# A change to a kernel

A Trainium2 kernel in raw Bass. Each change is traced through the code before it is run; then its result is given, and at the end why.

## The inputs

From the reference program:

~~~python
D_MODEL = 1024
BATCH = 1
SEQ = 512
DEPTH = 2
DEC_BATCH = 8
DEC_SEQ = 4
PAST_LEN = 2048
PAGE_SIZE = 128
N_MIXERS = 2
N_ATTN_LAYERS = (DEPTH + 1) // 2
N_CONV_LAYERS = DEPTH // 2
HEAD_DIM = 64
N_HEADS = D_MODEL // HEAD_DIM
N_KV_HEADS = 4
GQA_GROUP = N_HEADS // N_KV_HEADS
WINDOW = 128
BLOCK = WINDOW
WIN_BUF = min(WINDOW, PAST_LEN)
CONV_WIDTH = 31
D_CONV = D_MODEL
N_GROUPS = 4
EXPERTS_PER_GROUP = 8
N_EXPERTS = N_GROUPS * EXPERTS_PER_GROUP
TOP_K_IN_GROUP = 2
D_EXPERT = D_MODEL // 4
EPS = 1e-6
NEG_INF = -1e30
kernel_name = 'hybrid_swa_sink_conformer_hmoe_step'
_drawn_inputs = setup_inputs
def setup_inputs(seed: int = 0) -> dict:
    key = jax.random.key(seed)
    ks = jax.random.split(key, 32)
    f32 = jnp.float32
    def nrm(k, shape, scale):
        return jax.random.normal(k, shape, f32) * scale
    qkv_out = (N_HEADS + 2 * N_KV_HEADS) * HEAD_DIM
    return {
        'x_prompt': nrm(ks[0], (BATCH, SEQ, D_MODEL), 1.0),
        'x_sample': nrm(ks[1], (DEC_BATCH, DEC_SEQ, D_MODEL), 1.0),
        'cache_k': nrm(ks[2], (N_ATTN_LAYERS, DEC_BATCH, WIN_BUF, N_KV_HEADS, HEAD_DIM), 1.0),
        'cache_v': nrm(ks[3], (N_ATTN_LAYERS, DEC_BATCH, WIN_BUF, N_KV_HEADS, HEAD_DIM), 1.0),
        'state_conv': nrm(ks[4], (N_CONV_LAYERS, DEC_BATCH, CONV_WIDTH - 1, D_CONV), 1.0),
        'w_qkv': nrm(ks[5], (N_ATTN_LAYERS, D_MODEL, qkv_out), D_MODEL ** -0.5),
        'w_o': nrm(ks[6], (N_ATTN_LAYERS, N_HEADS * HEAD_DIM, D_MODEL), (N_HEADS * HEAD_DIM) ** -0.5),
        'attn_sinks': nrm(ks[7], (N_ATTN_LAYERS, N_HEADS), 0.5),
        'w_pw1': nrm(ks[8], (N_CONV_LAYERS, D_MODEL, 2 * D_CONV), D_MODEL ** -0.5),
        'b_pw1': nrm(ks[9], (N_CONV_LAYERS, 2 * D_CONV), 0.02),
        'w_dw': nrm(ks[10], (N_CONV_LAYERS, CONV_WIDTH, D_CONV), CONV_WIDTH ** -0.5),
        'b_dw': nrm(ks[11], (N_CONV_LAYERS, D_CONV), 0.02),
        'conv_ln_g': 1.0 + nrm(ks[12], (N_CONV_LAYERS, D_CONV), 0.02),
        'conv_ln_b': nrm(ks[13], (N_CONV_LAYERS, D_CONV), 0.02),
        'w_pw2': nrm(ks[14], (N_CONV_LAYERS, D_CONV, D_MODEL), D_CONV ** -0.5),
        'b_pw2': nrm(ks[15], (N_CONV_LAYERS, D_MODEL), 0.02),
        'norm_mix_g': 1.0 + nrm(ks[16], (DEPTH, D_MODEL), 0.02),
        'norm_ffn_g': 1.0 + nrm(ks[17], (DEPTH, D_MODEL), 0.02),
        'w_group_router': nrm(ks[18], (DEPTH, D_MODEL, N_GROUPS), D_MODEL ** -0.5),
        'b_group_router': nrm(ks[19], (DEPTH, N_GROUPS), 0.01),
        'w_expert_router': nrm(ks[20], (DEPTH, D_MODEL, N_EXPERTS), D_MODEL ** -0.5),
        'b_expert_router': nrm(ks[21], (DEPTH, N_EXPERTS), 0.01),
        'w_gate': nrm(ks[22], (DEPTH, N_EXPERTS, D_MODEL, D_EXPERT), D_MODEL ** -0.5),
        'w_up': nrm(ks[23], (DEPTH, N_EXPERTS, D_MODEL, D_EXPERT), D_MODEL ** -0.5),
        'w_down': nrm(ks[24], (DEPTH, N_EXPERTS, D_EXPERT, D_MODEL), D_EXPERT ** -0.5),
        'final_norm_g': 1.0 + nrm(ks[25], (D_MODEL,), 0.02),
    }
def setup_inputs(seed=0):
    import zlib
    import numpy as np
    out = dict(_drawn_inputs(seed))
    spreads = {}
    factors = {}
    for name, (base, spread) in spreads.items():
        noise = np.random.default_rng([zlib.crc32(name.encode()), seed]).standard_normal(out[name].shape)
        drawn = base * np.exp(spread * noise) if base else spread * noise
        out[name] = jnp.asarray(drawn.astype(out[name].dtype))
    for name, factor in factors.items():
        out[name] = (out[name] * factor).astype(out[name].dtype)
    return out
~~~

## The kernel

This version passes the check below. Parts that the changes do not touch are left out, as marked.

~~~python
from contextlib import ExitStack
import numpy as np
import concourse.bass as bass
from concourse import mybir
from concourse.alu_op_type import AluOpType as ALU
F32 = mybir.dt.float32
F32R = mybir.dt.float32r
I32 = mybir.dt.int32
U32 = mybir.dt.uint32
ACT = mybir.ActivationFunctionType
AX_X = mybir.AxisListType.X
ds = bass.ds
P = 128
D = 1024
KT = D // P
NP, NB, NQ = 512, 8, 4
NS = NB * NQ
T = NP + NS
TH = T // 2
NT = 5
H, HKV, DH = 16, 4, 64
G4 = H // HKV
WIN = 128
CW = 31
HIST = CW - 1
SEG = HIST + NQ
UW = HIST + NP + NB * SEG
NG, EG, NE = 4, 8, 32
NR = NG + NE
F = 256
CAP = 64
# ... lines 32 to 44 left out
END_TAPS = 10
assert ACT_TAPS % 4 == 0
def rows_of(t):
    return P if t < 4 else NS
class Steps:
# ... lines 50 to 53 left out
    def done(self, ins):
        ins.then_inc(self.sem, 1)
        self.n += 1
# ... lines 57 to 66 left out
def hybrid_step(nc, x_prompt, x_sample, cache_k, cache_v, state_conv, w_qkv, w_o, attn_sinks,
# ... lines 68 to 72 left out
    def sb(name, shape, dt=F32):
        return ctx.enter_context(nc.sbuf_tensor(name, shape, dt))
# ... lines 75 to 82 left out
    with ctx:
        ps = ctx.enter_context(nc.psum_tensor("ps", [P, 8, 512], F32))
        x_T = sb("x_T", [P, KT, T])
        at = {}
        at["h_T"] = nc.sbuf_base
        h_T = sb("h_T", [P, KT, T])
        at["ring"] = nc.sbuf_base
        ring = sb("ring", [P, 3, 6144])
        wring = sb("wring", [P, 2, KT, P])
        at["A"] = nc.sbuf_base
        areaA = sb("areaA", [P, KT * T])
        at["B"] = nc.sbuf_base
        areaB = sb("areaB", [P, KT * UW])
        at["C"] = nc.sbuf_base
        areaC = sb("areaC", [P, KT * T])
        at["S"] = nc.sbuf_base
        areaS = sb("areaS", [P, 5120])
# ... lines 100 to 106 stand in the diff
        attn_cols = sb("attn_cols", [P, 144])
        rstd_row = sb("rstd_row", [P, T])
        v_rows = sb("v_rows", [P, NT, 256])
        idx = sb("idx", [P, 12], U32)
        half_col = small[:, 150:151]
        h_rows = nc.dram_tensor("h_rows", [T, D], F32, kind="Internal").ap()
# ... lines 113 to 115 left out
        def halves(name, shape, area, first=0):
            return nc.alloc_sbuf_tensor_at(name, shape, F32R, offset=at[area] + 4 * first)
        w_halves_C = halves("w_halves_C", [P, 2, 2, KT, P], "C")
        w_halves_A = halves("w_halves_A", [P, 2, 2, KT, P], "A")
        back_operand = (halves("x_high", [P, KT, T], "h_T")[:, :, :], halves("x_low", [P, KT, T], "B", 2048)[:, :, :])
        h_flat = h_T[:, :, :].rearrange("p k t -> p (k t)")
        c_T = areaA[:, :].rearrange("p (k t) -> p k t", t=T)
        state_rows = areaA[0:4 * HIST, 0:2048].rearrange("p (i n) -> p i n", i=2)
        eps_col = small[:, 0:1]
        alibi = areaB[:, 0:H * 256].rearrange("p (h s) -> p h s", h=H)
# ... lines 126 to 130 left out
        NK = WIN + NS
# ... lines 132 to 135 left out
        half = lambda a: a.rearrange("p (c t) -> p c t", c=2)
# ... lines 137 to 146 left out
        def first_columns(sp, name, w, at):
            columns_landed[name] = [nc.alloc_semaphore(f"{name}_weights_landed{s}") for s in range(2)]
            for s in range(2):
                sp.dma_start(wring[:, s], columns(w, at[s])).then_inc(columns_landed[name][s], 16)
        gateup_landed, down_landed = {}, {}
        route_landed = {}
        b_rows = small[:, 84:84 + NR]
# ... lines 154 to 161 left out
        def attention_stage():
# ... lines 163 to 212 left out
            squared, rooted, inverted, diag_ready = sem("mix_squared"), sem("mix_rooted"), sem("mix_inverted"), sem("mix_diag_ready")
# ... lines 214 to 258 left out
            with nc.Block() as block:
                @block.sync
                def _(sp):
                    for t in range(NT):
                        src = x_prompt2[t * P:(t + 1) * P, :] if t < 4 else x_sample2
                        sp.dma_start(x_in[0:rows_of(t), t, :], src).then_inc(x_landed[t], 16)
# ... lines 265 to 292 left out
                    sp.dma_start(w_route[:, :, 0:NG], w_group_router[0].rearrange("(k p) g -> p k g", p=P)).then_inc(route_landed[0], 16)
                    sp.dma_start(w_route[:, :, NG:NR], w_expert_router[0].rearrange("(k p) g -> p k g", p=P)).then_inc(route_landed[0], 16)
                    sp.dma_start(b_rows[:, 0:NG], b_group_router[0:1, :].to_broadcast([P, NG])).then_inc(route_landed[0], 16)
                    sp.dma_start(b_rows[:, NG:NR], b_expert_router[0:1, :].to_broadcast([P, NE])).then_inc(route_landed[0], 16)
# ... lines 297 to 308 left out
                @block.gpsimd
                def _(gp):
                    c = Steps(gp, const_step)
                    c.done(gp.memset(ident[:, :], 0.0))
# ... lines 313 to 319 stand in the diff
                    c.done(gp.memset(small[0:CAP, 150:151], 0.0))
                    c.done(gp.affine_select(ident[:, :], ident[:, :], [[-1, P]], ALU.not_equal, 1.0,
                                            base=0, channel_multiplier=1))
                    c.link(gp.affine_select(before[:, :], ones[:, :], [[1, P]], ALU.is_gt, 0.0,
                                            base=0, channel_multiplier=-1))
                    gp.wait_ge(v_ready, 1)
                    a = Steps(gp, tables)
                    a.link(gp.iota(dist, [[-1, 2 * P]], base=WIN, channel_multiplier=1,
                                   allow_small_or_imprecise_dtypes=True))
                    a.link(gp.affine_select(dist, dist, [[-1, 2 * P]], ALU.is_ge, HIDE, base=WIN, channel_multiplier=1))
                    a.link(gp.affine_select(dist, dist, [[1, 2 * P]], ALU.is_gt, HIDE, base=0, channel_multiplier=-1))
                    for h in range(H):
                        a.done(gp.tensor_scalar(alibi[:, h, :], dist, -8.0 * 2.0 ** (-8.0 * (h + 1) / H), None, ALU.mult))
                    d = Steps(gp, masks)
                    d.done(gp.iota(s_dist[:, 0:WIN], [[-1, WIN]], base=WIN, channel_multiplier=0,
                                   allow_small_or_imprecise_dtypes=True))
                    d.done(gp.iota(s_dist[:, WIN:NK], [[0, NB], [-1, NQ]], base=0, channel_multiplier=0,
# ... lines 337 to 341 left out
                    d.done(gp.tensor_scalar(hidden[:, 0:WIN], s_dist[:, 0:WIN], float(WIN), HIDE, ALU.is_ge, ALU.mult))
                    d.link(gp.tensor_scalar(hidden[:, WIN:NK], s_dist[:, WIN:NK], 0.0, HIDE, ALU.is_lt, ALU.mult))
                    d.link(gp.tensor_tensor(s_dist, s_dist, hidden, ALU.add))
                    d.done(gp.tensor_copy(s_bias[:, :, 0:WIN], s_dist[:, 0:WIN].unsqueeze(1).to_broadcast([P, NB, WIN])))
                    d.link(gp.tensor_copy(s_bias[:, :, WIN:NK], s_dist[:, WIN:NK].unsqueeze(1).to_broadcast([P, NB, NS])))
                    for t in range(NQ):
                        view = s_bias[:, :, WIN:NK].rearrange("p b (c t) -> p b c t", t=NQ)[:, :, :, t]
                        d.done(gp.affine_select(view, view, [[1, NB], [-1, NB]], ALU.is_equal, HIDE,
                                                base=0, channel_multiplier=0))
# ... lines 351 to 354 left out
                def _(pe):
# ... lines 356 to 428 left out
                    def score(j, hf):
# ... lines 430 to 434 left out
                        for n in (2 * hf, 2 * hf + 1):
                            for a in range(2):
                                lo = DH * a
# ... lines 438 to 440 left out
                    def turn(j, n):
                        pe.wait_ge(normed, 4 * j + n + 1)
                        after(pe, probs_kept, 4 * j + n - 1)
                        for a in range(2):
                            for c in halves_of(n):
                                mm = pe.transpose(turned_bank(n)[:, a, c, :], probs[:, j % 2, n, a, c * P:(c + 1) * P], ident[:, :])
                        mm.then_inc(probs_turned, 1)
# ... lines 448 to 459 left out
                    def sample_scores():
                        pe.wait_ge(q_kept, 8)
                        pe.wait_ge(k_kept, 2)
                        for b in range(NB):
                            for new in range(2):
                                for g in range(HKV):
                                    lo, m = DH * (g % 2), g // 2
                                    q = s_q_new[lo:lo + DH, b].rearrange("p k t -> p (k t)")
                                    keys = k_T[lo:lo + DH, m, NP:T] if new else s_keys_T[lo:lo + DH, b, m, :]
                                    at = slice(WIN, NK) if new else slice(0, WIN)
# ... lines 470 to 566 left out
                def _(act):
                    rows = [(V_MIX, norm_mix_g), (V_FFN, norm_ffn_g), (V_BA, b_pw1.rearrange("l (a n) -> (l a) n", a=2)),
                            (V_BDW, b_dw), (V_LNG, conv_ln_g), (V_LNB, conv_ln_b), (V_BPW2, b_pw2), (V_DW, w_dw[0])]
                    for at, src in rows:
                        act.dma_start(vals[at:at + src.shape[0], :], src).then_inc(vals_landed, 16)
                    def take(t):
                        r, b = rows_of(t), 2 * (t % 3)
                        act.wait_ge(x_turned, t + 1)
                        nc.scalar.activation(x_T[:, :, t * P:t * P + r],
                                             ps[:, b:b + 2, :].rearrange("p b (k t) -> p (b k) t", t=P)[:, :, 0:r],
                                             ACT.Copy).then_inc(x_kept, 1)
                    def x_highs(t):
                        r = rows_of(t)
                        act.wait_ge(x_gain_done, t + 1)
                        nc.scalar.activation(x_high[:, :, t * P:t * P + r], x_gained[:, t % 2, :, 0:r], ACT.Copy).then_inc(x_high_done, 1)
                    def high(i):
# ... lines 583 to 585 left out
                        nc.scalar.activation(w[:, s, 0], wring[:, s], ACT.Copy).then_inc(w_high[s], 1)
# ... lines 587 to 595 left out
                    nc.scalar.activation(v_halves[:, 0], w_v, ACT.Copy).then_inc(v_high, 1)
# ... lines 597 to 604 left out
                    nc.scalar.activation(rstd_row[:, 0:NP], ps[:, 6, :], ACT.Copy).then_inc(rstd_kept, 1)
                    nc.scalar.activation(rstd_row[:, NP:T], ps[:, 7, 0:NS], ACT.Copy).then_inc(rstd_kept, 1)
# ... lines 607 to 615 left out
                    for r in range(4):
                        act.wait_ge(keys_turned, r + 1)
                        nc.scalar.activation(s_keys_T[:, 2 * r:2 * r + 2].rearrange("p b m s -> p (b m s)"), ps[:, 6 + r % 2, :],
                                             ACT.Copy).then_inc(keys_kept, 1)
# ... lines 620 to 632 left out
                    def keep(j, n):
# ... lines 634 to 637 left out
                        nc.scalar.activation(p_T[:, i % 3, :, c:2, :], turned_bank(n)[:, :, c:2, :], ACT.Copy).then_inc(probs_kept, 1)
                    def keep_out_high(j):
                        act.wait_ge(mixed, 4 * j + 4)
                        nc.scalar.activation(o_high[:, j, 0:NP], ps[:, 6, :], ACT.Copy).then_inc(o_high_done, 1)
# ... lines 642 to 667 left out
                    nc.scalar.activation(s_p_T.rearrange("p b r -> p (b r)"), ps[:, 2:4, :].rearrange("p c n -> p (c n)"),
                                         ACT.Copy).then_inc(s_kept, 1)
                    act.wait_ge(s_o_kept, HKV)
                    nc.scalar.activation(o_high[:, :, NP:T], s_o, ACT.Copy).then_inc(s_o_high, 1)
                    for n in range(KT):
# ... lines 673 to 677 left out
                        nc.scalar.activation(sq[:, n % 2, :], x_T[:, n, :], ACT.Square).then_inc(x_squared, 1)
                @block.vector
                def _(v):
# ... lines 681 to 683 left out
                    def gain(t):
# ... lines 685 to 687 left out
                        v.tensor_tensor(x_gained[:, t % 2, :, 0:r], x_T[:, :, t * P:t * P + r],
                                        chan[:, :, V_MIX:V_MIX + 1].to_broadcast([P, KT, r]), ALU.mult).then_inc(x_gain_done, 1)
                    def x_lows(t):
                        r = rows_of(t)
                        v.wait_ge(x_high_done, t + 1)
                        at = slice(t * P, t * P + r)
# ... lines 694 to 710 left out
                    v.reciprocal(rstd_cols, rstd_cols).then_inc(inverted, 1)
                    v.wait_ge(inverted, 1)
# ... lines 713 to 723 left out
                    def keep_q(j):
# ... lines 725 to 727 left out
                        v.tensor_tensor(half(q_T[:, j % 2, :]), ps[:, 0:2, 0:TH], half(rstd_row[:, :]), ALU.mult).then_inc(norm_step, 1)
                        v.wait_ge(norm_step, j + 1)
                        v.tensor_copy(s_q_new[:, :, j, :], q_T[:, j % 2, NP:T].rearrange("p (b t) -> p b t", b=NB)).then_inc(q_kept, 1)
# ... lines 731 to 810 left out
                    for a in range(2):
                        v.tensor_tensor(o_twice[:, :, a, :], ps[:, 7, :].rearrange("p (b d) -> p b d", d=DH),
                                        s_inv.unsqueeze(2).to_broadcast([P, NB, DH]), ALU.mult).then_inc(s_normed, 1)
                    v.wait_ge(s_o_turned, 1)
                    spread_out = ps[:, 2:4, :].rearrange("p c (b r) -> p (c b) r", r=P)
                    for g in range(HKV):
                        lo, m = DH * (g % 2), g // 2
# ... lines 818 to 821 left out
                    v.tensor_tensor(o_low[:, :, NP:T], s_o, o_high[:, :, NP:T].bitcast(F32), ALU.subtract).then_inc(s_o_ready, 1)
# ... lines 823 to 832 left out
        std, rstd = areaS[:, 0:T], areaS[:, T:2 * T]
        def norm_stage(name, prefetch=None):
            sq = areaS[:, 2 * T:4 * T].rearrange("p (b t) -> p b t", b=2)
            squared, used, rooted = sem(name + "_squared"), sem(name + "_used"), sem(name + "_rooted")
            with nc.Block() as block:
# ... lines 838 to 842 left out
                def _(act):
                    for k in range(KT):
                        if k >= 2:
                            act.wait_ge(used, k - 1)
                        nc.scalar.activation(sq[:, k % 2, :], x_T[:, k, :], ACT.Square).then_inc(squared, 1)
# ... lines 848 to 870 left out
        class Columns:
# ... lines 872 to 878 left out
            def high(self, act, s, n):
                act.wait_ge(self.landed[s], self.step * n + self.step)
                after(act, self.projected[s], n)
                nc.scalar.activation(self.w[:, s, 0], wring[:, s], ACT.Copy).then_inc(self.high_ready[s], 1)
# ... lines 883 to 885 left out
            def x_high(self, source, k):
                nc.scalar.activation(self.x[0][:, k, :], source[:, k, :], ACT.Copy).then_inc(self.x_high_ready, 1)
# ... lines 888 to 911 left out
        def project_back_stage(name, w, w_halves, operand, norm, offset, l, rows_stored, stores):
# ... lines 913 to 918 left out
            inverted, scaled, out = sem(f"{name}_inverted"), sem(f"{name}_scaled"), sem(f"{name}_operand_ready")
            route_landed[l], route_scaled[l] = sem(f"route_weights_landed{l}"), sem(f"route_weights_scaled{l}")
            with nc.Block() as block:
                @block.sync
                def _(sp):
                    sp.dma_start(w_route[:, :, 0:NG], w_group_router[l].rearrange("(k p) g -> p k g", p=P)).then_inc(route_landed[l], 16)
                    sp.dma_start(w_route[:, :, NG:NR], w_expert_router[l].rearrange("(k p) g -> p k g", p=P)).then_inc(route_landed[l], 16)
                    sp.dma_start(b_rows[:, 0:NG], b_group_router[l:l + 1, :].to_broadcast([P, NG])).then_inc(route_landed[l], 16)
                    sp.dma_start(b_rows[:, NG:NR], b_expert_router[l:l + 1, :].to_broadcast([P, NE])).then_inc(route_landed[l], 16)
# ... lines 928 to 940 left out
                def _(pe):
# ... lines 942 to 949 left out
                    def turn(n):
                        for s in range(2):
                            pe.wait_ge(added[s], n)
                            cols.multiply(pe, s, n)
                            sums(2 * n + s - 2, s, isinstance(n, int) and n == 1 and s == 0, False)
# ... lines 955 to 960 left out
                def _(v):
                    if norm:
                        v.reciprocal(ln_std, ln_std).then_inc(inverted, 1)
                    if norm:
                        v.wait_ge(inverted, 1)
# ... lines 966 to 1008 left out
        def conv_stage():
# ... lines 1010 to 1017 left out
            inverted, scaled = sem("mix1_inverted"), sem("mix1_scaled")
# ... lines 1019 to 1035 left out
            with nc.Block() as block:
# ... lines 1037 to 1046 left out
                def _(pe):
# ... lines 1048 to 1061 left out
                    def taps(k, b, early, final=False):
# ... lines 1063 to 1070 left out
                        if final:
                            pe.wait_ge(end_diag_ready, END_TAPS)
                            for j in range(END_TAPS):
                                at = CW - END_TAPS + j
# ... lines 1075 to 1103 left out
                def _(act):
# ... lines 1105 to 1135 left out
                    for j in range(END_TAPS):
                        at = V_DW + CW - END_TAPS + j
                        nc.scalar.activation(end_diag[:, j, :], ident[:, :], ACT.Copy, scale=chan[:, 7, at:at + 1]).then_inc(end_diag_ready, 1)
                    multiply(7, False)
                @block.vector
                def _(v):
                    v.reciprocal(rstd, std).then_inc(inverted, 1)
                    v.wait_ge(inverted, 1)
# ... lines 1144 to 1231 left out
        def layernorm_stage():
# ... lines 1233 to 1242 left out
            with nc.Block() as block:
                @block.tensor
                def _(pe):
# ... lines 1246 to 1251 left out
                    for k in range(KT):
                        pe.wait_ge(squared, k + 1)
                        for c in range(2):
                            mm = pe.matmul(ps[:, 2 + c, 0:TH], ones[:, :], sq[:, k % 2, c * TH:(c + 1) * TH],
# ... lines 1256 to 1258 left out
                def _(v):
                    v.tensor_copy(fresh_T.rearrange("p k (b t) -> p k b t", b=NB), u_seg[:, :, :, HIST:SEG]).then_inc(fresh_ready, 1)
                    for k in range(KT):
                        v.scalar_tensor_tensor(half(c_T[:, k, :]), ps[:, 0:2, 0:TH], -1.0 / D, half(c_T[:, k, :]),
# ... lines 1263 to 1274 left out
                def _(act):
# ... lines 1276 to 1281 left out
                    nc.scalar.activation(half(ln_std), ps[:, 2:4, 0:TH], ACT.Sqrt, scale=1.0 / D, bias=eps_col).then_inc(rooted, 1)
                    act.wait_ge(rooted, 1)
        area_route = areaS[:, :]
        off = [0]
        def part(n):
            off[0] += n
            return area_route[:, off[0] - n:off[0]]
        logits = part(NT * (NG + NE)).rearrange("p (t e) -> p t e", t=NT)
        picked = [part(NT * NE).rearrange("p (t e) -> p t e", t=NT) for _ in range(2)]
# ... lines 1291 to 1297 stand in the diff
        g_exp, g_hot, g_rev = part(NT * NG).rearrange("p (t g) -> p t g", t=NT), part(NT * NG).rearrange("p (t g) -> p t g", t=NT), part(NE)
        counts, over, fullest_hot, most, spill, fullest = part(NE), part(2 * NE), part(NE), part(1), part(1), part(1)
        spill_int, fullest_int = part(1).bitcast(I32), part(1).bitcast(I32)
        assert off[0] <= 5120, off[0]
        final_gain, final_gain_landed = areaC[:, 3 * D:4 * D], nc.alloc_semaphore("final_gain_landed")
        rows_in = areaC[:, 0:RING * HALF].rearrange("p (s n) -> p s n", s=RING)
        rows_T = areaB[:, 0:2048].rearrange("p (s j r) -> p s j r", s=RING, j=4)
        rows_out = areaB[:, 2048:4096].rearrange("p (s n) -> p s n", s=RING)
        gateup = areaB[:, 4096:5120].rearrange("p (s f) -> p s f", s=RING)
        gated = areaB[:, 5120:5632].rearrange("p (s k r) -> p s k r", s=RING, k=2)
# ... lines 1308 to 1315 stand in the diff
            steps.link(v.scalar_tensor_tensor(pairs, number, -1.0, fars, ALU.add, ALU.add))
            steps.link(v.tensor_scalar(fars, pairs, float(T), -float(T), ALU.is_ge, ALU.mult))
            steps.link(v.tensor_tensor(toks, pairs, fars, ALU.add))
            steps.link(v.tensor_scalar(toks, toks, 2.0, half_col, ALU.mult, ALU.add))
            steps.link(v.tensor_scalar(pairs, pairs, 2.0, half_col, ALU.mult, ALU.add))
        TABLE_STEPS = 6
        table = lambda bank: ps[:, bank, 256:256 + NE]
        def make_table(v, steps, match_ready, table_made, n):
# ... lines 1324 to 1333 stand in the diff
            rstd = small[:, 124:124 + NT]
# ... lines 1335 to 1341 stand in the diff
            dif_ready, choice_ready, ranked = sem(f"route_dif_ready{l}"), sem(f"choice_ready{l}"), sem(f"ranked{l}")
            match_ready, table_made = sem(f"match_ready{l}"), sem(f"table_made{l}")
            h_stored = [sem(f"h_rows_stored{l}{b}") for b in range(3)]
            h_banks = (4, 6, 0)
            std_cols = ps[:, 3, 300:300 + NT]
            route_rows = ps[:, 2, 0:NT * NR].rearrange("p (t e) -> p t e", t=NT)
            rank_cols, count_cols = ps[:, 3, 0:NT * NE], ps[:, 3, NT * NE:(NT + 1) * NE]
            with nc.Block() as block:
                @block.sync
                def _(sp):
                    load_gateup(sp, l, 3, 3)
                    load_down(sp, l, 3, 3)
                    for t in range(NT):
                        r = rows_of(t)
# ... lines 1356 to 1359 left out
                @block.gpsimd
                def _(gp):
                    gp.iota(pair_no, [[T, 2], [P, NT]], base=1, channel_multiplier=1,
                            allow_small_or_imprecise_dtypes=True).then_inc(filled, 1)
                    gp.iota(g_rev, [[-1, NE]], base=NE, channel_multiplier=0,
                            allow_small_or_imprecise_dtypes=True).then_inc(filled, 1)
                    gp.memset(logits, 0.0).then_inc(filled, 1)
                    gp.memset(rows_in, 0.0).then_inc(filled, 1)
                    gp.wait_ge(filled, 4)
                @block.tensor
                def _(pe):
# ... lines 1371 to 1378 stand in the diff
                        r = rows_of(t)
                        mm = pe.matmul(std_cols[0:r, t:t + 1], std[0:1, t * P:t * P + r], ones[0:1, 0:1], start=True, stop=True)
                    mm.then_inc(std_turned, 1)
                    def turn(t):
                        r, b = rows_of(t), h_banks[t % 3]
                        if t >= 3:
                            pe.wait_ge(h_scaled, t - 2)
                        for k in range(KT):
# ... lines 1387 to 1411 stand in the diff
                    def keep(t):
                        r, b = rows_of(t), h_banks[t % 3]
                        act.wait_ge(turned, t + 1)
                        if t >= 3:
                            act.wait_ge(h_stored[t % 3], 16)
                        by_part = ps[0:r, b:b + 2, :].rearrange("p c n -> p (c n)").rearrange("t (p k) -> t k p", k=KT)
# ... lines 1418 to 1424 stand in the diff
                    act.wait_ge(dif_ready, 1)
                    nc.scalar.activation(g_exp, g_exp, ACT.Exp).then_inc(exped, 1)
                    nc.scalar.activation(tie, tie, ACT.Exp).then_inc(exped, 1)
                    keep(4)
                @block.vector
                def _(v):
                    s = Steps(v, step)
                    wide = lambda a, n: a.unsqueeze(2).to_broadcast([P, NT, n])
                    rev = lambda n: g_rev[:, NE - n:NE].unsqueeze(1).to_broadcast([P, NT, n])
                    for k in range(KT):
                        v.tensor_scalar(h_T[:, k, :], x_T[:, k, :], chan[:, k, V_FFN + l:V_FFN + l + 1], None,
                                        ALU.mult).then_inc(gained, 1)
                    v.wait_ge(std_turned, 1)
                    v.reciprocal(rstd[:, 0:4], std_cols[:, 0:4]).then_inc(inverted, 1)
                    v.reciprocal(rstd[0:NS, 4:5], std_cols[0:NS, 4:5]).then_inc(inverted, 1)
                    v.wait_ge(inverted, 2)
                    v.wait_ge(logits_done, 1)
                    v.wait_ge(filled, 3)
                    for t in range(NT):
                        r = rows_of(t)
                        s.done(v.scalar_tensor_tensor(logits[0:r, t, :], route_rows[0:r, t, :], rstd[0:r, t:t + 1], b_rows[0:r, :],
                                                      ALU.mult, ALU.add))
                    s.wait()
                    group, expert = logits[:, :, 0:NG], logits[:, :, NG:NG + NE]
                    s.link(v.tensor_reduce(g_top, group, AX_X, ALU.max))
                    s.link(v.tensor_tensor(g_hot, group, wide(g_top, NG), ALU.is_equal))
                    s.link(v.tensor_tensor(g_hot, g_hot, rev(NG), ALU.mult))
                    s.link(v.tensor_reduce(tie, g_hot, AX_X, ALU.max))
                    s.link(v.tensor_tensor(g_hot, g_hot, wide(tie, NG), ALU.is_equal))
                    s.link(v.tensor_tensor(g_exp, group, wide(g_top, NG), ALU.subtract))
                    by_group = lambda a: a.rearrange("p t (g e) -> p (t g) e", g=NG)
                    g_flat = g_hot.rearrange("p t g -> p (t g)").unsqueeze(2).to_broadcast([P, NT * NG, EG])
                    s.link(v.tensor_scalar(by_group(hot), g_flat, -1.0, -LOW, ALU.add, ALU.mult))
                    s.link(v.tensor_copy(taken, expert))
                    s.link(v.tensor_tensor(by_group(taken), by_group(taken), g_flat, ALU.mult))
                    s.link(v.tensor_tensor(taken, taken, hot, ALU.add))
                    for c, top in enumerate((e_top, e_next)):
                        s.link(v.tensor_reduce(top, taken, AX_X, ALU.max))
                        s.link(v.tensor_tensor(hot, taken, wide(top, NE), ALU.is_equal))
                        s.link(v.tensor_tensor(hot, hot, rev(NE), ALU.mult))
                        s.link(v.tensor_reduce(tie, hot, AX_X, ALU.max))
                        s.link(v.tensor_tensor(picked[c], hot, wide(tie, NE), ALU.is_equal))
                        if c == 0:
                            s.link(v.scalar_tensor_tensor(taken, picked[0], LOW, taken, ALU.mult, ALU.add))
                    for c in range(2):
                        s.done(v.memset(picked[c][32:64, 4, :], 0.0))
                        s.done(v.memset(picked[c][64:P, 4, :], 0.0))
                    s.wait()
                    v.tensor_tensor(taken, picked[0], picked[1], ALU.add).then_inc(choice_ready, 1)
                    v.tensor_tensor(tie, e_next, e_top, ALU.subtract).then_inc(dif_ready, 1)
                    for c in range(2):
                        s.link(v.tensor_tensor(tagged[c], picked[c], wide(pair_no[:, c * NT:(c + 1) * NT], NE), ALU.mult))
# ... lines 1477 to 1483 left out
                    ranks = rank_cols.rearrange("p (t e) -> p t e", t=NT)
                    for c in range(2):
                        s.link(v.tensor_tensor(hot, picked[c], ranks, ALU.mult))
# ... lines 1487 to 1495 left out
        def expert_stage(l):
# ... lines 1497 to 1504 left out
            next_step, next_match, next_table = sem(f"next_step{l}"), sem(f"next_match_ready{l}"), sem(f"next_table_made{l}")
# ... lines 1506 to 1549 left out
            def fill_idx(gp, s, e, sem_, of, at):
                gp.tensor_copy(idx[:, at + s:at + s + 1], of[:, ds(e, 1)]).then_inc(sem_, 1)
# ... lines 1552 to 1559 left out
            with nc.Block() as block:
                @block.sync
                def _(sp):
                    if l == 1:
                        sp.dma_start(final_gain, final_norm_g.rearrange("(a n) -> a n", a=1).to_broadcast([P, D])).then_inc(final_gain_landed, 16)
# ... lines 1565 to 1579 left out
                def _(gp):
# ... lines 1581 to 1597 left out
                    turns = (NE - AHEAD - RING) // RING
# ... lines 1599 to 1611 left out
                def _(pe):
                    def turn(x):
                        pe.wait_ge(gathered[x.s], 16 * x.q + 16)
                        after(pe, turned_kept, x.e - 1)
                        turn_rows(pe, x.s, x.odd).then_inc(turned, 1)
# ... lines 1617 to 1625 left out
                    def step(x, first, final):
                        if not final:
                            turn(x.shift(1))
                        if not first:
                            hidden(x.shift(-1))
                        pe.wait_ge(turned_kept, x.e + 1)
                        pe.wait_ge(gateup_landed[l][x.s], 32 * x.q + 32)
# ... lines 1633 to 1640 stand in the diff
                    everywhere(pe, step)
                    hidden(Nth(0, last))
                    out(Nth(0, last))
                @block.scalar
# ... lines 1645 to 1665 left out
                def _(v):
# ... lines 1667 to 1678 left out
                    def next_rows():
# ... lines 1680 to 1692 left out
                        v.wait_ge(next_table, 1)
# ... lines 1694 to 1703 left out
        def overflow_stage(l, turn_rows, gate_and_up, turn_hidden, down, keep_turned, keep_gateup, silu_gate, times_up, keep_out,
                           fill_idx, gather, scatter):
            names = ("idle match_ready table_made table_ready table_step landed idx_ready gathered turned turned_kept gateup_done "
                     "gateup_kept hid_turned silued hid_kept down_done out_kept scattered").split()
            o = {n: sem(f"more_{n}{l}") for n in names}
            with nc.Block() as block:
                def over(eng, body, before_round=None, before=None):
                    spilled = eng.value_load(spill_int[0:1, 0:1], min_val=0, max_val=2 * NE)
                    with eng.If(spilled > 1):
                        if before:
                            before()
                        with eng.Fori(0, CHUNKS - 1) as j:
                            if before_round:
                                before_round(j)
                            with eng.Fori(0, NE) as e:
                                body(e, NE * j + e, j)
# ... lines 1720 to 1727 left out
                def _(gp):
# ... lines 1729 to 1736 left out
                        gp.wait_ge(o["scattered"], 16 * n + 16)
                        gp.sem_inc(o["idle"], 1)
                    over(gp, body, before=lambda: gp.sem_inc(o["idle"], 1))
# ... lines 1740 to 1747 stand in the diff
                        pe.wait_ge(o["turned_kept"], n + 1)
                        pe.wait_ge(o["landed"], 48 * n + 48)
                        gate_and_up(pe, 0, 0).then_inc(o["gateup_done"], 1)
# ... lines 1751 to 1767 left out
                def _(v):
                    def table_of(j):
                        v.wait_ge(o["idle"], NE * j + 1)
                        s = Steps(v, o["table_step"], (TABLE_STEPS + 1) * j)
                        s.link(v.tensor_scalar(rank, rank, -float(CAP), None, ALU.add))
                        make_table(v, s, o["match_ready"], o["table_made"], j)
# ... lines 1774 to 1780 left out
        def combine_stage(l):
# ... lines 1782 to 1787 left out
            ssq, rstd = small[:, 140:145], small[:, 145:150]
# ... lines 1789 to 1841 left out
            def to_outputs():
                diag_ready, turned, summed = sem("weights_diag_ready"), sem("x_rows_turned"), sem("final_summed")
                squared, rooted, inverted = sem("final_squared"), sem("final_rooted"), sem("final_inverted")
                y_ready, y_stored = sem("y_ready"), sem("y_stored")
                with nc.Block() as block:
# ... lines 1847 to 1882 left out
                    def _(v):
# ... lines 1884 to 1888 left out
                        def finish(t):
                            r = rows_of(t)
                            v.wait_ge(rooted, t + 1)
                            v.reciprocal(rstd[0:r, t:t + 1], rstd[0:r, t:t + 1]).then_inc(inverted, 1)
                            v.wait_ge(inverted, t + 1)
                            v.scalar_tensor_tensor(pairs[0:r, t, 1, :], x_rows[0:r, t, :], rstd[0:r, t:t + 1], final_gain[0:r, :],
                                                   ALU.mult, ALU.mult).then_inc(y_ready, 1)
                        for t in range(NT):
                            v.tensor_scalar(diag[:, t, :], ident[:, :], weight[:, t:t + 1], None, ALU.mult).then_inc(diag_ready, 1)
# ... lines 1898 to 1945 left out
~~~

## The check

Each version is built for the chip and then run in the instruction-level simulator with its race detector on. The run must end, and the outputs must be finite and agree with the reference within bounds. A version can fail by a data race, a semaphore race, a deadlock, NaN or inf, wrong values, a read of memory that it has not written, or a refusal by the build. The simulator fills memory that was never written with NaN and refuses most reads of bytes that still belong to an earlier tile. The race detector takes semaphore waits and drains, with what follows from them, as order. Queue order serves between TensorE's matmuls and transposes, except in the row-tile case below; on another engine it does not order a compute instruction's write after an earlier compute instruction's read, whatever the distance. It also counts as data races, when nothing orders them, two engines on one PSUM bank and 32-partition quadrant, reads included; two matmuls from different row tiles of one tiling mode into one bank and quadrant; and two Pool instructions in which different Q7 cores both read or both write the same 16 partitions, the cores being counted from each operand's start partition. A wait on an engine's compute instruction covers its earlier compute instructions. Most reads of SBUF or PSUM bytes last written under another tensor's name are refused, padding included.

## Change 1, to the kernel above

~~~diff
--- before.py
+++ after.py
@@ -100,7 +100,7 @@
         ident = sb("ident", [P, P])
         ones = sb("ones", [P, P])
         before = sb("before", [P, P])
-        slot_no = sb("slot_no", [P, P])
+        slot_no = sb("slot_no", [P, CAP])
         chan = sb("chan", [P, KT, NV])
         w_route = sb("w_route", [P, KT, NG + NE])
         small = sb("small", [P, 160])
@@ -313,7 +313,7 @@
                     c.done(gp.memset(ones[:, :], 1.0))
                     c.done(gp.memset(eps_col, EPS))
                     c.done(gp.memset(ssq, 1.0))
-                    c.done(gp.iota(slot_no[:, :].rearrange("p (a s) -> p a s", a=2), [[0, 2], [1, CAP]], base=0, channel_multiplier=0,
+                    c.done(gp.iota(slot_no[:, :], [[1, CAP]], base=0, channel_multiplier=0,
                                    allow_small_or_imprecise_dtypes=True))
                     c.done(gp.memset(half_col, 1.0))
                     c.wait()
@@ -1291,7 +1291,7 @@
         tagged = [part(NT * NE).rearrange("p (t e) -> p t e", t=NT) for _ in range(2)]
         taken = part(NT * NE).rearrange("p (t e) -> p t e", t=NT)
         hot = part(NT * NE).rearrange("p (t e) -> p t e", t=NT)
-        match = part(2 * NT * P).rearrange("p (c s) -> p c s", s=P)
+        match = part(2 * NT * CAP).rearrange("p (c s) -> p c s", s=CAP)
         far, tok_of, pair_of = part(NE), part(NCH), part(NCH)
         pair_no, rank, rank_next, weight = part(2 * NT), part(2 * NT), part(2 * NT), part(2 * NT)
         g_top, g_sum, e_top, e_next, tie = part(NT), part(NT), part(NT), part(NT), part(NT)
@@ -1308,8 +1308,7 @@
         hid_T = areaB[:, 5632:6144].rearrange("p (s k r) -> p s k r", s=RING, k=2)
         def match_slots(v, ranks, match_ready):
             for c in range(2 * NT):
-                m = v.tensor_scalar(match[:, c, :], slot_no[:, :], ranks[:, c:c + 1], None, ALU.is_equal)
-            m.then_inc(match_ready, 1)
+                v.tensor_scalar(match[:, c, :], slot_no[:, :], ranks[:, c:c + 1], None, ALU.is_equal).then_inc(match_ready, 1)
         def half_row_numbers(v, steps, number, n, at):
             fars, pairs, toks = far[:, 0:n], pair_of[:, at:at + n], tok_of[:, at:at + n]
             steps.link(v.tensor_scalar(fars, number, 0.0, FAR, ALU.is_equal, ALU.mult))
@@ -1324,10 +1323,12 @@
             match_slots(v, rank, match_ready)
             v.wait_ge(table_made, n + 1)
             half_row_numbers(v, steps, table(3), NE, 0)
-        def table_matmuls(pe, table_made, bank):
+        def table_matmuls(pe, match_ready, j, table_made, bank):
             for c in range(2 * NT):
-                mm = pe.matmul(table(bank), match[:, c, :], tagged[c // NT][:, c % NT, :],
-                               start=(c == 0), stop=(c == 2 * NT - 1))
+                pe.wait_ge(match_ready, 2 * NT * j + c + 1)
+                for a in range(2):
+                    mm = pe.matmul(table(bank)[a * CAP:(a + 1) * CAP, :], match[:, c, :], tagged[c // NT][:, c % NT, :],
+                                   start=(c == 0), stop=(c == 2 * NT - 1))
             mm.then_inc(table_made, 1)
         def route_stage(l):
             std = areaB[:, 0:T]
@@ -1335,7 +1336,7 @@
             std_turned, inverted, gained = sem(f"std_turned{l}"), sem(f"rstd_ready{l}"), sem(f"x_gained{l}")
             h_scaled = sem(f"h_rows_scaled{l}")
             h_out = areaB[:, 2048:2048 + 3 * D].rearrange("p (b n) -> p b n", b=3)
-            logits_T = areaB[0:NR, 5120:5120 + T]
+            logits_T = areaB[:, 5120:5120 + T - 256]
             rooted, logits_T_done, logits_T_kept = sem(f"rooted{l}"), sem(f"logits_T_done{l}"), sem(f"logits_T_kept{l}")
             logits_done, turned = sem(f"logits_done{l}"), sem(f"x_turned{l}")
             filled, step, exped = sem(f"route_filled{l}"), sem(f"route_step{l}"), sem(f"route_exped{l}")
@@ -1371,8 +1372,8 @@
                     pe.wait_ge(route_scaled[l], 1)
                     for k in range(KT):
                         for c in range(2):
-                            mm = pe.matmul(ps[0:NR, c, 0:TH], w_route[:, k, :], x_T[:, k, c * TH:(c + 1) * TH],
-                                           start=(k == 0), stop=(k == KT - 1))
+                            mm = pe.matmul(ps[64 * c:64 * c + NR, 0, 0:(256, T - 256)[c]], w_route[:, k, :],
+                                           x_T[:, k, (0, 256)[c]:(256, T)[c]], start=(k == 0), stop=(k == KT - 1))
                     mm.then_inc(logits_T_done, 1)
                     pe.wait_ge(rooted, 1)
                     for t in range(NT):
@@ -1387,25 +1388,21 @@
                             mm = pe.transpose(ps[0:r, b + k // 4, (k % 4) * P:(k % 4 + 1) * P],
                                               h_T[:, k, t * P:t * P + r], ident[:, :])
                         mm.then_inc(turned, 1)
+                    pe.wait_ge(logits_T_kept, 2)
+                    for t in range(NT):
+                        r, lo, at = rows_of(t), 64 * (t // 2 > 0), (t - 2 * (t // 2 > 0)) * P
+                        mm = pe.transpose(route_rows[0:r, t, :], logits_T[lo:lo + NR, at:at + r], ident[lo:lo + NR, lo:lo + NR])
+                    mm.then_inc(logits_done, 1)
                     pe.wait_ge(gained, KT)
-                    turn(0)
-                    pe.wait_ge(logits_T_kept, 1)
                     for t in range(NT):
-                        r = rows_of(t)
-                        mm = pe.transpose(route_rows[0:r, t, :], logits_T[:, t * P:t * P + r], ident[0:NR, 0:NR])
-                    mm.then_inc(logits_done, 1)
-                    for t in range(1, NT):
                         turn(t)
                     pe.wait_ge(choice_ready, 1)
-                    for t in range(NT):
-                        out = rank_cols[:, t * NE:(t + 1) * NE]
-                        for u in range(t + 1):
-                            pe.matmul(out, (before if u == t else ones)[:, :], taken[:, u, :], start=(u == 0), stop=(u == t))
+                    pe.matmul(rank_cols, before[:, :], taken.rearrange("p t e -> p (t e)"), start=True, stop=False)
                     for u in range(NT):
-                        mm = pe.matmul(count_cols, ones[:, :], taken[:, u, :], start=(u == 0), stop=(u == NT - 1))
+                        mm = pe.matmul(ps[:, 3, (u + 1) * NE:(NT + 1) * NE].rearrange("p (t e) -> p t e", e=NE), ones[:, :],
+                                       taken[:, u:u + 1, :].to_broadcast([P, NT - u, NE]), start=False, stop=(u == NT - 1))
                     mm.then_inc(ranked, 1)
-                    pe.wait_ge(match_ready, 1)
-                    table_matmuls(pe, table_made, 3)
+                    table_matmuls(pe, match_ready, 0, table_made, 3)
                 @block.scalar
                 def _(act):
                     nc.scalar.activation(half(std), ps[:, 6:8, 0:TH], ACT.Sqrt, scale=1.0 / D, bias=eps_col).then_inc(rooted, 1)
@@ -1418,7 +1415,8 @@
                         nc.scalar.activation(h_out[0:r, t % 3, :].rearrange("t (k p) -> t k p", k=KT), by_part,
                                              ACT.Copy, scale=rstd[0:r, t:t + 1]).then_inc(h_scaled, 1)
                     act.wait_ge(logits_T_done, 1)
-                    nc.scalar.activation(half(logits_T), ps[0:NR, 0:2, 0:TH], ACT.Copy).then_inc(logits_T_kept, 1)
+                    nc.scalar.activation(logits_T[0:NR, 0:256], ps[0:NR, 0, 0:256], ACT.Copy).then_inc(logits_T_kept, 1)
+                    nc.scalar.activation(logits_T[64:64 + NR, :], ps[64:64 + NR, 0, 0:T - 256], ACT.Copy).then_inc(logits_T_kept, 1)
                     act.wait_ge(inverted, 2)
                     for t in range(4):
                         keep(t)
@@ -1633,8 +1631,7 @@
                         after(pe, gateup_kept, x.e - 1)
                         gate_and_up(pe, x.s, x.odd).then_inc(gateup_done, 1)
                         if first:
-                            pe.wait_ge(next_match, 1)
-                            table_matmuls(pe, next_table, 7)
+                            table_matmuls(pe, next_match, 0, next_table, 7)
                         else:
                             out(x.shift(-1))
                     turn(Nth(0, 0))
@@ -1740,8 +1737,7 @@
                 @block.tensor
                 def _(pe):
                     def table_of(j):
-                        pe.wait_ge(o["match_ready"], j + 1)
-                        table_matmuls(pe, o["table_made"], 3)
+                        table_matmuls(pe, o["match_ready"], j, o["table_made"], 3)
                     def body(e, n, j):
                         pe.wait_ge(o["gathered"], 16 * n + 16)
                         turn_rows(pe, 0, 0).then_inc(o["turned"], 1)
~~~

### Trace

1. Hunks in order.
- `slot_no` shrinks from [P, 128] to [P, 64].
- Its `iota` pattern becomes `[[1, CAP]]`.
- `match` shrinks to 10 blocks of 64, so later `part` offsets in `areaS` move down by 640 floats.
- `match_slots` increments `match_ready` ten times instead of once.
- `table_matmuls` waits per chunk and writes two 64-partition halves of `table(bank)`.
- `logits_T` becomes `areaB[:, 5120:5408]`, tokens 0-255 on partitions 0-39 and 256-543 on partitions 64-103.
- The router matmuls write PSUM bank 0, partitions 0-39 and 64-103.
- The PE order in `route_stage` changes: logits transposes come before every `turn`. The rank and count matmuls become six.
- ACT makes two copies into `logits_T`, two increments of `logits_T_kept`.
- The expert and overflow callers pass the match semaphore and `j`.

2. `slot_no`. The iota writes [P, 64] with values 0..63. The new match reads `slot_no[:, :]` of width 64 into `match[:, c, :]` of width 64. Both shapes agree and each byte is written. The `areaS` total falls, so the assertion on `off[0]` stays satisfied.

3. `match_ready` counts. Route stage: `j` = 0, so PE waits 1, 2, ..., 10, and DVE gives 10. In the overflow with j = 1 the waits are 11..20, and the second table brings the count from 10 to 20. Could PE meet a new table's match while it still reads the old? DVE passes `v.wait_ge(table_made, n + 1)` before a later table, and that increment is on the last PE matmul. PE's read of `match[:, 0, :]` overlaps DVE's write of `match[:, 1, :]`, which are 64 distinct floats. Does an earlier start collide in bank 3? The ten DVE instructions read only `slot_no` and `ranks` from SBUF, so all DVE PSUM reads issued before them are covered by the wait on the first. This closes for the printed code. Whatever else uses bank 7 in the expert stage is left out.

4. Table halves. For c = 0 the a = 0 matmul has `start` and writes partitions 0-63, quadrants 0 and 1. The a = 1 matmul has `start` and writes 64-127, quadrants 2 and 3. Does the second clear the first's bits? The Trainium skill's page on PSUM states that the clear covers the bank on the written quadrants only, so it does not. The contraction is over all 128 partitions, so there is one row tile and two column tiles, on disjoint quadrants. c = 9 ends both groups, and `mm` is the last-issued one; matmuls complete in order. Each half equals the former duplicated rows.

5. Router matmuls. `ps[0:40, 0, 0:256]` takes x_T columns 0:256, and `ps[64:104, 0, 0:288]` takes 256:544. The contraction is 128 rows, the outputs start at 0 and 64, and the quadrants are {0,1} and {2,3}. Both k = 0 starts are independent, and 288 fp32 fit the bank. ACT copies after `act.wait_ge(logits_T_done, 1)`. Both copies lie in `areaB` columns 5120-5407, past `h_out`, which ends at 5120. Later `turn(2)` writes banks 0 and 1; `pe.wait_ge(logits_T_kept, 2)` stands before it, so ACT's reads are ordered.

6. Is there a cycle in the new PE order? PE waits for `logits_T_kept` 2. ACT gives these before any `keep`, needing only `logits_T_done`, which PE gave earlier. DVE's `gained` and then `std_turned` need nothing from the turns. No cycle.

7. Logits transposes, trip by trip:
- t = 0: lo = 0, at = 0, r = 128; input partitions 0-39.
- t = 1: lo = 0, at = 128; input partitions 0-39.
- t = 2: lo = 64, at = 0; input partitions 64-103.
- t = 3: lo = 64, at = 128.
- t = 4: lo = 64, at = 256, r = 32, columns 256-287.

Values: token 256 sits at column 0 of the upper half, which agrees. The `ident[64:104, 64:104]` block is an identity. The arithmetic is right.

8. Where do these five write? `route_rows = ps[:, 2, 0:NT * NR]` is bank 2 throughout. Trip 1 writes partitions 0-127 at columns 40-79; trip 2 writes partitions 0-127 at columns 80-119. Both contract over 40 partitions, more than 32 and no more than 64, so each takes a 64-row tile. The page on TensorE in the Trainium skill takes the row tile from where the SBUF operands start: row 0 for t = 1 and row 64 for t = 2. Both have 128 output columns, hence one tiling mode.

9. Does anything order trip 1 before trip 2? Between the iterations there is only the assignment to `r, lo, at`; the sole wait, `pe.wait_ge(logits_T_kept, 2)`, precedes the loop, and the increment `mm.then_inc(logits_done, 1)` follows it. Queue order on TensorE does not serve across row tiles of one tiling mode that write one bank and quadrant. Disjoint columns do not help, since the rule goes by bank and quadrant. All four quadrants of bank 2 are shared by t = 1 and t = 2. The page on PSUM warns that such writes from different row tiles of one mode raise the collision error. The former code kept input partitions 0-39 for all five, so one row tile. This is a bank conflict on every schedule, as the check counts it.

10. Rank and count. The first matmul starts bank 3 and writes columns 0-159 with `before` times each tile. Trip u = 0 adds to blocks 1-5; block 5 (columns 160-191) has its bits clear, so on a chip it is overwritten. u = 2 adds to blocks 3-5, and u = 4 only to block 5. Block t receives tiles u < t plus its own `before` term, and block 5 all five. On a chip the results match the former loops. The broadcast source repeats elements only on the read side, with at most 160 columns. The early `stop=False` on `rank_cols` changes no value. Waits: `choice_ready` covers DVE's writes of `taken` and its reads of `std_cols` in bank 3.

11. Weighing. Tables, router halves and semaphore counts all close. A fault is the pair of row tiles (rows 0-63 and rows 64-127) writing bank 2 back to back with no wait, met first in `route_stage(0)`. The values would probably still agree, but the detector should report a PSUM data race there. The remaining doubt is whether the 40-row operands at start 0 are placed in a 64-row tile, as their size implies.

Verdict before the run: it fails with a data race (chance of passing: 7 in 100).

### Result

The version failed with a data race.

~~~text
PsumBankConflict: PSUM bank conflict (core 0): PE WRITE(ps) and the earlier PE WRITE(ps) both use PSUM bank 2, partitions 0-31, and nothing orders them: the earlier instruction is PE instruction #1522 and engine PE is only synchronized with PE instructions through #1515. PSUM collision: two Tensor Engine matmuls from different row tiles (stationary operands at SBUF partitions 0 and 64, tiling mode 64x128) write the same PSUM bank quadrant (partitions 0-127 and 0-127) without ordering. The PE array runs different row tiles of one tiling mode concurrently; on trn2 this is NRT error 1004 (PSUM_COLLISION) at 4 or more fp32 columns per matmul and silently wrong sums at 1-2 columns.
Prior Instruction I-2843 :  PE Matmult out=[dt.float32@ps_set+1060:[[4096, 128], [1, 36]]] in=[dt.float32@ident_set:[[128, 36], [1, 36]], dt.float32@areaB_set+5248:[[6512, 36], [1, 128]]] start_tensor_calc=True stop_tensor_calc=True is_transpose=True tile_size=(64, 128) tile_position=(0, 0) 
Current Instruction I-2844 :  PE Matmult out=[dt.float32@ps_set+1096:[[4096, 128], [1, 36]]] in=[dt.float32@ident_set+8256:[[128, 36], [1, 36]], dt.float32@areaB_set+421888:[[6512, 36], [1, 128]]] start_tensor_calc=True stop_tensor_calc=True is_transpose=True tile_size=(64, 128) tile_position=(64, 0) 
~~~

## Why change 1 failed

Another version passed the same check. Against the failing version (the hunks that bear on the fault; 2 others are left out):

~~~diff
--- before.py
+++ after.py
@@ -1344,8 +1345,8 @@
             match_ready, table_made = sem(f"match_ready{l}"), sem(f"table_made{l}")
             h_stored = [sem(f"h_rows_stored{l}{b}") for b in range(3)]
             h_banks = (4, 6, 0)
-            std_cols = ps[:, 3, 300:300 + NT]
-            route_rows = ps[:, 2, 0:NT * NR].rearrange("p (t e) -> p t e", t=NT)
+            std_cols = ps[:, 1, 300:300 + NT]
+            route_rows = lambda t: ps[:, 2, t * NR:(t + 1) * NR] if t < 2 else ps[:, 3, 320 + (t - 2) * NR:320 + (t - 1) * NR]
             rank_cols, count_cols = ps[:, 3, 0:NT * NE], ps[:, 3, NT * NE:(NT + 1) * NE]
             with nc.Block() as block:
                 @block.sync
@@ -1382,6 +1384,8 @@
                     mm.then_inc(std_turned, 1)
                     def turn(t):
                         r, b = rows_of(t), h_banks[t % 3]
+                        if t == 2:
+                            pe.wait_ge(inverted, 2)
                         if t >= 3:
                             pe.wait_ge(h_scaled, t - 2)
                         for k in range(KT):
@@ -1391,13 +1395,13 @@
                     pe.wait_ge(logits_T_kept, 2)
                     for t in range(NT):
                         r, lo, at = rows_of(t), 64 * (t // 2 > 0), (t - 2 * (t // 2 > 0)) * P
-                        mm = pe.transpose(route_rows[0:r, t, :], logits_T[lo:lo + NR, at:at + r], ident[lo:lo + NR, lo:lo + NR])
+                        mm = pe.transpose(route_rows(t)[0:r, :], logits_T[lo:lo + NR, at:at + r], ident[lo:lo + NR, lo:lo + NR])
                     mm.then_inc(logits_done, 1)
                     pe.wait_ge(gained, KT)
                     for t in range(NT):
                         turn(t)
                     pe.wait_ge(choice_ready, 1)
-                    pe.matmul(rank_cols, before[:, :], taken.rearrange("p t e -> p (t e)"), start=True, stop=False)
+                    pe.matmul(ps[:, 3, 0:(NT + 1) * NE], before[:, :], taken_and_none.rearrange("p t e -> p (t e)"), start=True, stop=False)
                     for u in range(NT):
                         mm = pe.matmul(ps[:, 3, (u + 1) * NE:(NT + 1) * NE].rearrange("p (t e) -> p t e", e=NE), ones[:, :],
                                        taken[:, u:u + 1, :].to_broadcast([P, NT - u, NE]), start=False, stop=(u == NT - 1))
@@ -1437,10 +1441,10 @@
                     v.reciprocal(rstd[0:NS, 4:5], std_cols[0:NS, 4:5]).then_inc(inverted, 1)
                     v.wait_ge(inverted, 2)
                     v.wait_ge(logits_done, 1)
-                    v.wait_ge(filled, 3)
+                    v.wait_ge(filled, 4)
                     for t in range(NT):
                         r = rows_of(t)
-                        s.done(v.scalar_tensor_tensor(logits[0:r, t, :], route_rows[0:r, t, :], rstd[0:r, t:t + 1], b_rows[0:r, :],
+                        s.done(v.scalar_tensor_tensor(logits[0:r, t, :], route_rows(t)[0:r, :], rstd[0:r, t:t + 1], b_rows[0:r, :],
                                                       ALU.mult, ALU.add))
                     s.wait()
                     group, expert = logits[:, :, 0:NG], logits[:, :, NG:NG + NE]
~~~

The logits transposes all write PSUM bank 2, because `route_rows` was `ps[:, 2, 0:NT * NR]`. The change puts tokens 0-255 of `logits_T` on partitions from 0 and the rest on partitions from 64, chosen by `lo = 64 * (t // 2 > 0)`. NR is 4 + 32 = 36, so both message instructions use a 64-row tile. The t = 1 transpose (I-2843, position (0, 0)) writes columns 36-71 and the t = 2 transpose (I-2844, position (64, 0)) writes columns 72-107. No wait stands between them.

The rule, stated by the check, the message and the Trainium skill's PSUM page, is that different row tiles of one tiling mode may not write one bank and quadrant unordered. Before the change, `logits_T[:, t * P:t * P + r]` started at partition 0 for every t, so one row tile served.

The repair's `route_rows(t)` keeps t < 2 in bank 2 and sends t >= 2 to bank 3, a cure, since no bank receives both row tiles from this loop. Bank 3 held `std_cols`, which DVE reads with nothing ordering that before the new writes, so it moves to bank 1. `turn(2)`, which writes banks 0 and 1, then waits on `inverted`.

A chip would be harmed: at 36 columns, above 4, the page gives error 1004.

The trace in hindsight. The forecast was right. Steps 8 and 9 decided it: t = 1 and t = 2 in bank 2, row tiles 0 and 64, no wait between. The message confirms the pair and settles step 11's doubt with `tile_size=(64, 128)`. One number is wrong throughout, since NR is 36, not 40. Steps 1, 7 and 9: "partitions 0-39" is 0-35, and in steps 1 and 7 "64-103" is 64-99. Step 5: "`ps[0:40, 0, 0:256]`" ends at 36 and "`ps[64:104, 0, 0:288]`" at 100. Step 7: "`ident[64:104, 64:104]`" is 64:100. Step 8: "columns 40-79" is 36-71, "columns 80-119" is 72-107, and "contract over 40 partitions" is 36. Step 11: "40-row operands" is 36. The 64-row conclusion survives. Step 3 left bank 7's other users open, on left-out lines.

To carry over. When a change moves part of a TensorE operand to another start partition, list the bank and quadrant that each small-K transpose or matmul writes, and check that no two row tiles of one tiling mode share one without a wait.
